# Expert routing on the vector engine: finer waits in the top-k search, the softmax normalisation and row offset moved into the search, two scratch tiles removed

A Trainium2 kernel in raw Bass, reviewed for correctness before it was run.

## The reference

~~~python
import jax, jax.numpy as jnp
from jax import lax
import numpy as np
D_MODEL = 1024
BATCH = 1
SEQ = 128
DEPTH = 2
DEC_BATCH = 1
DEC_SEQ = 512
PAST_LEN = 128
GRID_W = 64
N_MIXERS = 2
N_ATTN_LAYERS = (DEPTH + N_MIXERS - 1) // N_MIXERS
N_POOL_LAYERS = DEPTH // N_MIXERS
N_HEADS = 8
N_KV_HEADS = 2
HEAD_DIM = 128
GROUP = N_HEADS // N_KV_HEADS
QKV_DIM = (N_HEADS + 2 * N_KV_HEADS) * HEAD_DIM
ROPE_AXIS_DIM = HEAD_DIM // 2
ROPE_THETA = 10000.0
Q_BLOCK = 128
POOL_WINDOWS = (2, 4, 8, 16)
N_POOL_GROUPS = 4
POOL_GROUP_DIM = D_MODEL // N_POOL_GROUPS
PEER_HEADS = 8
PEER_N_KEYS = 128
PEER_N_EXPERTS = PEER_N_KEYS * PEER_N_KEYS
PEER_TOPK = 16
PEER_QUERY_DIM = 256
PEER_HALF = PEER_QUERY_DIM // 2
PEER_BLOCK = 128
EPS = 1e-6
kernel_name = "hybrid_dit_gqa_pool_peer_step"
def rmsnorm(x, g):
    xf = x.astype(jnp.float32)
    y = xf * lax.rsqrt(jnp.mean(xf * xf, axis=-1, keepdims=True) + EPS)
    return y.astype(x.dtype) * g
def adaln(cond, w, b):
    m = jax.nn.silu(cond) @ w + b
    return jnp.split(m, 6, axis=-1)
def modulate(x, g, shift, scale):
    return rmsnorm(x, g) * (1.0 + scale) + shift
def grid_rope_tables(n):
    rows = n // GRID_W
    row = jnp.repeat(jnp.arange(rows), GRID_W).astype(jnp.float32)
    col = jnp.tile(jnp.arange(GRID_W), rows).astype(jnp.float32)
    half = ROPE_AXIS_DIM // 2
    inv = jnp.power(ROPE_THETA, -jnp.arange(half, dtype=jnp.float32) / half)
    ar = row[:, None] * inv[None, :]
    ac = col[:, None] * inv[None, :]
    return (jnp.cos(ar), jnp.sin(ar), jnp.cos(ac), jnp.sin(ac))
def rotate(x, cos, sin):
    half = x.shape[-1] // 2
    cos = cos[:, None, :].astype(x.dtype)
    sin = sin[:, None, :].astype(x.dtype)
    x1, x2 = x[..., :half], x[..., half:]
    return jnp.concatenate([x1 * cos - x2 * sin, x1 * sin + x2 * cos], axis=-1)
def apply_rope2d(x, tables):
    cr, sr, cc, sc = tables
    return jnp.concatenate([rotate(x[..., :ROPE_AXIS_DIM], cr, sr),
                            rotate(x[..., ROPE_AXIS_DIM:], cc, sc)], axis=-1)
def qkv_proj(h, w_qkv, q_g, k_g):
    b, s, _ = h.shape
    qkv = h @ w_qkv
    nq = N_HEADS * HEAD_DIM
    nk = N_KV_HEADS * HEAD_DIM
    q = qkv[..., :nq].reshape(b, s, N_HEADS, HEAD_DIM)
    k = qkv[..., nq:nq + nk].reshape(b, s, N_KV_HEADS, HEAD_DIM)
    v = qkv[..., nq + nk:].reshape(b, s, N_KV_HEADS, HEAD_DIM)
    return rmsnorm(q, q_g), rmsnorm(k, k_g), v
def block_attention(q, k, v):
    b, s = q.shape[:2]
    nb = s // Q_BLOCK
    qb = q.reshape(b, nb, Q_BLOCK, N_KV_HEADS, GROUP, HEAD_DIM).transpose(1, 0, 2, 3, 4, 5)
    scale = HEAD_DIM ** -0.5
    def one(qi):
        sc = jnp.einsum('bqkgd,btkd->bkgqt', qi, k).astype(jnp.float32) * scale
        p = jax.nn.softmax(sc, axis=-1).astype(v.dtype)
        return jnp.einsum('bkgqt,btkd->bqkgd', p, v)
    o = lax.map(one, qb)
    return o.transpose(1, 0, 2, 3, 4, 5).reshape(b, s, N_HEADS * HEAD_DIM)
def pool_mixer(h, w, scale):
    b, s, _ = h.shape
    hf = h.astype(jnp.float32)
    t = jnp.arange(s)
    outs = []
    for j, win in enumerate(POOL_WINDOWS):
        xg = hf[..., j * POOL_GROUP_DIM:(j + 1) * POOL_GROUP_DIM]
        cs = jnp.concatenate([jnp.zeros((b, 1, POOL_GROUP_DIM), jnp.float32), jnp.cumsum(xg, axis=1)], axis=1)
        lo = jnp.clip(t - win // 2, 0, s)
        hi = jnp.clip(t + win // 2, 0, s)
        mean = (cs[:, hi] - cs[:, lo]) / (hi - lo).astype(jnp.float32)[None, :, None]
        outs.append((mean - xg).astype(h.dtype) @ w[j])
    return jnp.concatenate(outs, axis=-1) * scale
def peer(h, wq, keys, u, v):
    b, s, d = h.shape
    x = h.reshape(-1, d)
    t = x.shape[0]
    q = (x @ wq).reshape(t, PEER_HEADS, 2, PEER_HALF)
    sc = jnp.einsum('thpc,hpnc->thpn', q, keys).astype(jnp.float32)
    s_top, i_top = lax.top_k(sc, PEER_TOPK)
    cand = (s_top[:, :, 0, :, None] + s_top[:, :, 1, None, :]).reshape(t, PEER_HEADS, PEER_TOPK * PEER_TOPK)
    cs, ci = lax.top_k(cand, PEER_TOPK)
    i1 = jnp.take_along_axis(i_top[:, :, 0], ci // PEER_TOPK, axis=-1)
    i2 = jnp.take_along_axis(i_top[:, :, 1], ci % PEER_TOPK, axis=-1)
    idx = i1 * PEER_N_KEYS + i2
    g = jax.nn.softmax(cs, axis=-1).astype(h.dtype)
    nb = t // PEER_BLOCK
    xb = x.reshape(nb, PEER_BLOCK, d)
    ib = idx.reshape(nb, PEER_BLOCK, PEER_HEADS, PEER_TOPK)
    gb = g.reshape(nb, PEER_BLOCK, PEER_HEADS, PEER_TOPK)
    def one(args):
        xi, ii, gi = args
        a = jnp.einsum('thkd,td->thk', u[ii], xi)
        act = jax.nn.gelu(a, approximate=False) * gi
        return jnp.einsum('thk,thkd->td', act, v[ii])
    out = lax.map(one, (xb, ib, gb))
    return out.reshape(b, s, d)
def setup_inputs(seed: int = 0) -> dict:
    key = jax.random.key(seed)
    ks = jax.random.split(key, 24)
    f32 = jnp.float32
    nrm = lambda k, shp: jax.random.normal(k, shp, f32)
    return {
        "x_prompt": nrm(ks[0], (BATCH, SEQ, D_MODEL)),
        "x_sample": nrm(ks[1], (DEC_BATCH, DEC_SEQ, D_MODEL)),
        "cache_k": nrm(ks[2], (DEC_BATCH, N_ATTN_LAYERS, PAST_LEN, N_KV_HEADS, HEAD_DIM)),
        "cache_v": nrm(ks[3], (DEC_BATCH, N_ATTN_LAYERS, PAST_LEN, N_KV_HEADS, HEAD_DIM)),
        "c": nrm(ks[4], (DEC_BATCH, D_MODEL)),
        "c_ctx": nrm(ks[5], (D_MODEL,)),
        "ada_w": nrm(ks[6], (DEPTH, D_MODEL, 6 * D_MODEL)) * (0.5 * D_MODEL ** -0.5),
        "ada_b": nrm(ks[7], (DEPTH, 6 * D_MODEL)) * 0.02,
        "norm_mix_g": 1.0 + 0.1 * nrm(ks[8], (DEPTH, D_MODEL)),
        "norm_ffn_g": 1.0 + 0.1 * nrm(ks[9], (DEPTH, D_MODEL)),
        "final_norm_g": 1.0 + 0.1 * nrm(ks[10], (D_MODEL,)),
        "attn_w_qkv": nrm(ks[11], (N_ATTN_LAYERS, D_MODEL, QKV_DIM)) * D_MODEL ** -0.5,
        "attn_q_norm_g": 1.0 + 0.1 * nrm(ks[12], (N_ATTN_LAYERS, HEAD_DIM)),
        "attn_k_norm_g": 1.0 + 0.1 * nrm(ks[13], (N_ATTN_LAYERS, HEAD_DIM)),
        "attn_w_o": nrm(ks[14], (N_ATTN_LAYERS, N_HEADS * HEAD_DIM, D_MODEL)) * (N_HEADS * HEAD_DIM) ** -0.5,
        "pool_w": nrm(ks[15], (N_POOL_LAYERS, N_POOL_GROUPS, POOL_GROUP_DIM, POOL_GROUP_DIM)) * POOL_GROUP_DIM ** -0.5,
        "pool_scale": 1.0 + 0.1 * nrm(ks[16], (N_POOL_LAYERS, D_MODEL)),
        "peer_wq": nrm(ks[17], (DEPTH, D_MODEL, PEER_HEADS * PEER_QUERY_DIM)) * D_MODEL ** -0.5,
        "peer_keys": nrm(ks[18], (DEPTH, PEER_HEADS, 2, PEER_N_KEYS, PEER_HALF)) * PEER_HALF ** -0.5,
        "peer_u": nrm(ks[19], (DEPTH, PEER_N_EXPERTS, D_MODEL)) * D_MODEL ** -0.5,
        "peer_v": nrm(ks[20], (DEPTH, PEER_N_EXPERTS, D_MODEL)),
    }
def reference(x_prompt, x_sample, cache_k, cache_v, c, c_ctx, ada_w, ada_b, norm_mix_g, norm_ffn_g,
              final_norm_g, attn_w_qkv, attn_q_norm_g, attn_k_norm_g, attn_w_o, pool_w, pool_scale,
              peer_wq, peer_keys, peer_u, peer_v):
    x = x_prompt
    new_k_list = []
    new_v_list = []
    for i in range(DEPTH):
        sh1, sc1, g1, sh2, sc2, g2 = adaln(c_ctx, ada_w[i], ada_b[i])
        h = modulate(x, norm_mix_g[i], sh1, sc1)
        j = i // N_MIXERS
        if i % N_MIXERS == 0:
            q, k, v = qkv_proj(h, attn_w_qkv[j], attn_q_norm_g[j], attn_k_norm_g[j])
            new_k_list.append(k)
            new_v_list.append(v)
            mix = block_attention(q, k, v) @ attn_w_o[j]
        else:
            mix = pool_mixer(h, pool_w[j], pool_scale[j])
        x = x + g1 * mix
        h = modulate(x, norm_ffn_g[i], sh2, sc2)
        x = x + g2 * peer(h, peer_wq[i], peer_keys[i], peer_u[i], peer_v[i])
    y_prompt = rmsnorm(x, final_norm_g)
    new_k = jnp.stack(new_k_list, axis=1)
    new_v = jnp.stack(new_v_list, axis=1)
    x = x_sample
    tables = grid_rope_tables(x_sample.shape[1])
    for i in range(DEPTH):
        sh1, sc1, g1, sh2, sc2, g2 = [m[:, None, :] for m in adaln(c, ada_w[i], ada_b[i])]
        h = modulate(x, norm_mix_g[i], sh1, sc1)
        j = i // N_MIXERS
        if i % N_MIXERS == 0:
            q, k, v = qkv_proj(h, attn_w_qkv[j], attn_q_norm_g[j], attn_k_norm_g[j])
            q = apply_rope2d(q, tables)
            k = apply_rope2d(k, tables)
            k_all = jnp.concatenate([cache_k[:, j], k], axis=1)
            v_all = jnp.concatenate([cache_v[:, j], v], axis=1)
            mix = block_attention(q, k_all, v_all) @ attn_w_o[j]
        else:
            mix = pool_mixer(h, pool_w[j], pool_scale[j])
        x = x + g1 * mix
        h = modulate(x, norm_ffn_g[i], sh2, sc2)
        x = x + g2 * peer(h, peer_wq[i], peer_keys[i], peer_u[i], peer_v[i])
    y_sample = rmsnorm(x, final_norm_g)
    return (y_prompt, y_sample, new_k, new_v)
_drawn_inputs = setup_inputs
def setup_inputs(seed=0):
    import zlib
    import numpy as np
    out = dict(_drawn_inputs(seed))
    spreads = {}
    factors = {'attn_q_norm_g': 2.679}
    for name, (base, spread) in spreads.items():
        noise = np.random.default_rng([zlib.crc32(name.encode()), seed]).standard_normal(out[name].shape)
        drawn = base * np.exp(spread * noise) if base else spread * noise
        out[name] = __import__('jax').numpy.asarray(drawn.astype(out[name].dtype))
    for name, factor in factors.items():
        out[name] = (out[name] * factor).astype(out[name].dtype)
    return out
~~~

## The kernel before

This version passed the check below.

Parts that the change does not touch are left out, as marked.

~~~python
from contextlib import ExitStack
import numpy as np
import concourse.bass as bass
from concourse import mybir
ALU = mybir.AluOpType
ACT = mybir.ActivationFunctionType
AX = mybir.AxisListType
F32 = mybir.dt.float32
U32 = mybir.dt.uint32
P = 128
D = 1024
K = D // P
DEPTH = 2
TS, TP = 512, 128
T = TS + TP
TILES = T // P
SEGS = ((0, TS), (TS, T))
NH, NKV, HD = 8, 2, 128
KT = (P + TS) // P
SCALE = HD ** -0.5
EPS = 1e-6
WINDOWS = (2, 4, 8, 16)
PH, NKEY, TOPK = 8, 128, 16
HP = 2 * PH
BLOCKS = ((0, 1, 16), (1, 2, 8), (3, 4, 4), (7, 9, 2))
CANDS = sum(n * w for _, n, w in BLOCKS)
NCAND = CANDS - 1
NE = NKEY * NKEY
CH = 512
NADA = 6 * D // CH
NMIX = 2 * D // CH
PAD = 8
PW = PAD + TS + 2 * PAD + TP + PAD
PSEG = ((PAD, PAD + TS), (3 * PAD + TS, 3 * PAD + T))
LOWEST = -3.0e38
GT = 2
DT = TILES - GT
TD = DT * P
NG = GT * P
RING = 8
GROUP = 8
GROUPS = NKEY // GROUP
ITERS = GROUPS // 2
ROWS = NG // ITERS
PER = ROWS // GROUP
PAIRS = NKEY // 2
TB = 64
HOT = 4
SLOTS = 4
HALF = PH // 2
UNITS = 2 * TILES
CHUNKS = 4 * TILES
SCR = 3
F32R = mybir.dt.float32r
O_C = 0
O_B = O_C + 2 * K
O_G = O_B + DEPTH * 6 * K
O_H = O_G + 5 * K
O_PS = O_H + 2
N_SMALL = O_PS + K
C_ID, C_ONE, C_ROT, C_IO, C_SEL = 0, P, 2 * P, 3 * P, 4 * P
C_TH = C_SEL + 2
C_RT = C_TH + TOPK
N_RT = sum(w - 1 for w in WINDOWS)
N_CONST = C_RT + N_RT
CG = 4
CW = P // CG
ADA_FIRST = [(0, j) for j in range(NMIX)]
ADA_MID = [(0, j) for j in range(NMIX, 5 * D // CH)]
ADA_LATER = ([(0, j) for j in range(5 * D // CH, NADA)] + [(1, j) for j in range(5 * D // CH)],
             [(1, j) for j in range(5 * D // CH, NADA)])
def order_of_units():
    def norm(i):
        return [(("norm", i), "A"), (("ntok", i), "A"), (("nrow", i), "A")]
    def ada(some, i):
        return ([(("ada",) + some[i], "A")] if i < len(some) else []) + ([(("adat",) + some[i - 1], "A")] if i else [])
    o = []
# ... lines 78 to 114 left out
def route_order(L):
    late = [("ada",) + a for a in ADA_LATER[L]]
    done = []
    def next_ada():
        unit = late[len(done)]
        done.append(unit)
        return [unit] + ([("adat",) + done[-2][1:]] if len(done) > 1 else [])
    def queries(t, some):
        return [("wq", L, t, j) for j in some]
    o = queries(0, range(4)) + queries(1, range(4))
# ... lines 125 to 137 left out
def build(nc, ins, outs):
    xT_d, small_d, const_d, trig_d, ck_d, cv_d, ada_d, qkv_d, wo_d, pw_d, wq_d, keys_d, u_d, v_d, uT_d, vP_d = ins
    y_d, nk_d, nv_d = outs
    ORDER = order_of_units()
    A, Dn, Tn, Mn = {}, {}, {}, {}
    BEFORE, R, R_END = {}, {}, {}
# ... lines 144 to 157 left out
    STORES, LAST_LOAD = {}, {}
# ... lines 159 to 170 left out
    CN = {c[0]: n for n, c in enumerate(chunks)}
    with ExitStack() as ctx:
        def sb(name, shape, dt=F32, where=None):
            return (where or ctx).enter_context(nc.sbuf_tensor(name, shape, dt))
        def sem(name):
            return ctx.enter_context(nc.semaphore(name))
        bankA = [ctx.enter_context(nc.psum_tensor(f"bankA{i}", [P, 1024], F32)) for i in range(2)]
        bankD = [ctx.enter_context(nc.psum_tensor(f"bankD{i}", [P, 1024], F32)) for i in range(2)]
        gates_d = nc.dram_tensor("gates_scratch", [TD // TB, P, NKEY, TB], F32).ap()
# ... lines 180 to 200 left out
        with ExitStack() as front:
# ... lines 202 to 222 left out
            QT, OT = qT[:, 0:NH, :], qT[:, NH:2 * NH, :]
            PT = sq[:, :, :].rearrange("p k t -> p (k t)").rearrange("p (b j q) -> p b j q", b=2, j=KT)
            with ExitStack() as rt:
                gbuf = sb("gbuf", [P, 2, NKEY, TB], where=rt)
                hot = sb("hot", [P, SLOTS, 2, HOT, P], where=rt)
                mask = sb("mask", [P, 2, HALF, TOPK, TOPK], where=rt)
                sc = sb("sc", [P, SCR, 4, NKEY], where=rt)
                sc2 = sb("sc2", [P, 8, NKEY], where=rt)
                cand = sb("cand", [P, HALF, CANDS], where=rt)
                cand2 = sb("cand2", [P, HALF, CANDS], where=rt)
                top = sb("top", [P, 2, HALF, TOPK], where=rt)
                topi = sb("topi", [P, 2, HALF, TOPK], U32, where=rt)
                topf = sb("topf", [P, 2, HALF, TOPK], where=rt)
                csv = sb("csv", [P, HALF, TOPK], where=rt)
                csi = sb("csi", [P, HALF, TOPK], U32, where=rt)
                pick = sb("pick", [P, 3, HALF * TOPK], U32, where=rt)
                low4 = sb("low4", [P, 1], U32, where=rt)
                pickf = sb("pickf", [P, 2, HALF * TOPK], where=rt)
                i12 = sb("i12", [P, 2, 2, PH * TOPK], where=rt)
                gt = sb("gt", [P, 2, PH * TOPK], where=rt)
                gsum = sb("gsum", [P, PH], where=rt)
                pickT = sb("pickT", [P, 3, P], where=rt)
                qtok = sb("qtok", [P, CH], where=rt)
                qTt = sb("qTt", [P, CH], where=rt)
            with ExitStack() as pl:
                pads = sb("pads", [P, K, PW], where=pl)
                win2 = sb("win2", [P, 2, 2, PW], where=pl)
            with ExitStack() as dn:
                uraw = sb("uraw", [P, 2, 2 * D], where=dn)
                vraw = sb("vraw", [P, 2, 2 * D], where=dn)
                hh = sb("hh", [P, K, TD], F32R, where=dn)
                hl = sb("hl", [P, K, TD], F32R, where=dn)
                htok = sb("htok", [P, GT, D], where=dn)
# ... lines 256 to 263 left out
        ngp = TD // TB * 4 * TB
        gp = [wflat[:, i * ngp:(i + 1) * ngp].rearrange("p (b i t) -> p b i t", i=4, t=TB) for i in range(2)]
        rowsB = wflat[:, 2 * ngp:2 * ngp + (RING - TILES) * D].rearrange("p (r d) -> p r d", d=D)
        acc = wflat[:, 2 * K * CH - GT * D:2 * K * CH].rearrange("p (t d) -> p t d", d=D)
        hrows = hT[:, :, :].rearrange("p k t -> p (k t)").rearrange("p (r d) -> p r d", d=D)
        row_buf = [hrows[:, j, :] if j < TILES else rowsB[:, j - TILES, :] for j in range(RING)]
        own = [A[("nrow", 2 * L + 1)] % 2 for L in range(DEPTH)]
        ring = [[bankA[1 - own[L]][:, 512 * i:512 * (i + 1)] for i in range(2)] for L in range(DEPTH)]
        turned = [bankA[own[L]][:, 0:512] for L in range(DEPTH)]
        scored = [bankA[own[L]][:, 512:1024] for L in range(DEPTH)]
        htok_bank = [[bankA[own[L]], bankD[1]] for L in range(DEPTH)]
        iotap = bankD[0][:, 512:512 + P]
        ytok = uraw[:, :, :].rearrange("p s d -> p (s d)")[:, 0:DT * D].rearrange("p (t d) -> p t d", d=D)
        abank = [bankA[0][:, 512 * i:512 * i + TD] for i in range(2)]
        ybank = [bankA[1], bankD[0], bankD[1]]
        small_ready = sem("small_ready")
        in_ready = sem("in_ready")
        att_in = sem("att_in")
        keys_ready = sem("keys_ready")
        pads_zeroed = sem("pads_zeroed")
        chunk_ready = [sem(f"chunk_ready{i}") for i in range(2)]
        row_ready = [sem(f"row_ready{i}") for i in range(RING)]
        a_full = sem("a_full")
        a_free = sem("a_free")
        d_full = sem("d_full")
# ... lines 289 to 360 left out
        def _(sp):
# ... lines 362 to 386 left out
            def expert_loads(L):
                def group(g, last=False):
                    for p in range(GROUP // 2):
# ... lines 390 to 395 left out
                        if p % 2 and not last:
                            sp.wait_ge(wm_ready, q + (2 + 4))
                            load_gates(g * GROUP + (2 * p + 6), p // 2)
                sp.wait_ge(stored[0], 16 * ((L + 1) * DT + 1))
                for p in range(2):
                    load_u(L, p, p)
                for p in range(2):
                    load_v(L, p, p)
                sp.wait_ge(stored[1], 16 * ((L + 1) * DT + 1))
                sp.wait_ge(r_full, R_END[L])
                load_gates(0, 0)
# ... lines 407 to 413 left out
            for n, (name, last) in enumerate(chunks):
# ... lines 415 to 441 left out
                if n in LAST_LOAD:
                    L = LAST_LOAD[n]
# ... lines 444 to 452 left out
        def _(pool):
            pool.sem_inc(hotg_ready, 1)
            for L in range(DEPTH):
# ... lines 456 to 460 left out
                def pick_keys(s):
                    v, n = L * UNITS + s, L * (UNITS - 1) + s
                    pool.wait_ge(mask_ready, v + 1)
                    for c in range(2):
                        last = pool.tensor_tensor(
# ... lines 466 to 469 left out
                    m3 = mask[:, :, :, :, :].rearrange("p c t k a -> p (c t k) a")
                    pool.tensor_tensor(m3[:, :, 0:8], m3[:, :, 0:8], m3[:, :, 8:16], ALU.add).then_inc(mask_folded, 1)
                    pool.wait_ge(mask_folded, n * 2 + 1)
                    pool.tensor_tensor(m3[:, :, 0:4], m3[:, :, 0:4], m3[:, :, 4:8], ALU.add).then_inc(mask_folded, 1)
                    pool.wait_ge(mask_folded, n * 2 + 2)
                    pool.tensor_tensor(m3[:, :, 0:2], m3[:, :, 0:2], m3[:, :, 2:4], ALU.add).then_inc(mask_halved, 1)
                    pool.wait_ge(mask_halved, n + 1)
                    t, hf = divmod(s, 2)
# ... lines 478 to 482 left out
                def scale_hot(t):
                    pool.wait_ge(pickT_ready, t + 1 + L * DT)
                    with pool.Fori(0, P // HOT // SLOTS) as k:
                        for b in range(SLOTS):
                            pool.wait_ge(hot_ready, (t + L * DT) * (P // HOT) + k * SLOTS + (b + 1))
                            pool.sem_inc(pool_passed, 1)
                            t0 = k * SLOTS * HOT + b * HOT
                            pool.tensor_tensor(
                                hot[:, b, 0, :, :], hot[:, b, 0, :, :],
                                pickT[:, 2, bass.ds(t0, HOT)].unsqueeze(2).to_broadcast([P, HOT, P]),
                                ALU.mult).then_inc(hotg_ready, 1)
                def gather(table, slot, g):
                    pool.indirect_dma_start(
# ... lines 496 to 527 left out
        def _(act):
# ... lines 529 to 532 left out
            def turn_and_score(u):
                L = u // CHUNKS
                act.wait_ge(qT_full, u + 1)
                act.copy(qTt[:, :], turned[L]).then_inc(qT_copied, 1)
                if u >= SCR:
                    act.wait_ge(sc_used, u - SCR + 1)
                act.wait_ge(sc_full, u + 1)
                act.copy(sc[:, u % SCR, :, :], scored[L].rearrange("p (c n) -> p c n", n=NKEY)).then_inc(sc_copied, 1)
            def exponent(L, t):
                act.wait_ge(gexp_in, L * TILES + t + 1)
                act.activation(gt[:, t % 2, :], gt[:, t % 2, :], ACT.Exp).then_inc(gexp_out, 1)
            def keep_gates(L, t):
                for half in range(2):
                    n0 = ((L * DT + t) * 2 + half) * (TB // HOT)
                    act.wait_ge(stored[half], 16 * (L * DT + t + 1))
                    with act.Fori(0, TB // HOT // 2) as k:
                        for b in range(2):
# ... lines 550 to 553 left out
            def route(L):
                waiting = None
                for name in route_order(L):
                    kind = name[0]
                    if kind == "wq":
                        if waiting is not None:
                            turn_and_score(waiting)
                            if waiting == L * CHUNKS + 6:
# ... lines 562 to 573 left out
                    elif kind == "adat":
# ... lines 575 to 577 left out
                        act.copy(mod[:, name[1], j // 2, 4 * (j % 2):4 * (j % 2) + 4, :],
                                 ring[L][n % 2][:, 0:8].rearrange("p (m c) -> p m c", c=2)).then_inc(r_free, 1)
                    if waiting is not None:
                        turn_and_score(waiting)
                        waiting = None
                    if kind == "gates":
                        exponent(L, name[2] + 1)
                        keep_gates(L, name[2])
                    elif kind == "htok":
                        act.wait_ge(stored[1], 16 * ((L + 1) * DT + 1))
                        act.copy(hh[:, :, :], hT[:, :, 0:TD]).then_inc(split_h, 1)
                        for j in range(GT):
# ... lines 590 to 592 left out
            def experts(L):
# ... lines 594 to 625 left out
                group(GROUPS - 1, last=True)
                act.wait_ge(v_done, (L + 1) * NKEY + 2)
                act.copy(ytok[:, 0, :], ybank[0][:, :]).then_inc(yt_act, 1)
                act.copy(ytok[:, 2, :], ybank[2][:, :]).then_inc(yt_act, 1)
# ... lines 630 to 641 left out
            for name, cls in ORDER:
# ... lines 643 to 650 left out
                if kind == "norm":
                    i = name[1]
                    if i == 0:
                        act.wait_ge(in_ready, 32)
                        act.wait_ge(step, 1)
                    act.activation(actg[:, 0:1], epsb[:, 0:1], ACT.Sqrt)
                    for k in range(K):
# ... lines 658 to 698 left out
                    w = KT * P if name[1] % TILES < TILES - 1 else P
                    act.activation(prob[:, b, 0:w], bank[:, 0:w], ACT.Exp, bias=smx[:, b, 1:2],
                                   scale=SCALE, accum_out=smx[:, b, 2:3]).then_inc(a_free, 1)
                elif kind == "pv":
                    act.copy(OT[:, name[1], :], bank[:, 0:T]).then_inc(m_free, 1)
        @block.vector
        def _(v):
            steps = [0]
            def then(ins):
                steps[0] += 1
                ins.then_inc(step, 1)
                v.wait_ge(step, steps[0])
            def modulation(L, j0, j1, norms):
                bias = small[:, O_B + L * 6 * K:O_B + (L + 1) * 6 * K].rearrange("p (j k) -> p j k", j=6)
                last = ("adat", L, j1 * D // CH - 1)
                if last in Mn:
                    v.wait_ge(m_free, Mn[last] + 1)
                elif last in R:
                    v.wait_ge(r_free, R[last] + 1)
                else:
                    v.wait_ge(a_free, A[last] + 1)
                then(v.tensor_tensor(mod[:, L, j0:j1, :, :], mod[:, L, j0:j1, :, :],
                                     bias[:, j0:j1].unsqueeze(3).to_broadcast([P, j1 - j0, K, 2]), ALU.add))
                for n in norms:
                    g0 = O_G + (2 * L + n) * K
                    then(v.scalar_tensor_tensor(out=amod[:, L, n, :, :], in0=mod[:, L, 3 * n + 1, :, :], scalar=1.0,
                                                in1=small[:, g0:g0 + K].unsqueeze(2).to_broadcast([P, K, 2]),
                                                op0=ALU.add, op1=ALU.mult))
                if L == 1 and j0 == 0:
                    then(v.tensor_tensor(mod[:, L, 2, :, :], mod[:, L, 2, :, :],
                                         small[:, O_PS:O_PS + K].unsqueeze(2).to_broadcast([P, K, 2]), ALU.mult))
            def norm(i):
                L, n = divmod(i, 2)
                v.wait_ge(a_free, A[("ntok", i)] + 1)
                v.reciprocal(rstd[:, :], rstd[:, :]).then_inc(rstd_ready, 1)
                if i == 0:
                    modulation(0, 0, 2, (0,))
# ... lines 736 to 753 left out
            def attention():
                v.wait_ge(att_in, 48)
                def head_norm(s):
# ... lines 757 to 763 left out
                    v.scalar_tensor_tensor(out=qn[:, b, :], in0=qraw[:, b, 0:TS], scalar=g, in1=hstd[:, b, 0:TS],
                                           op0=ALU.mult, op1=ALU.mult).then_inc(qn_ready, 1)
                def rotary(s):
                    n = Dn[("rot", s)]
# ... lines 768 to 771 left out
                    v.wait_ge(d_full, n + 1)
                    v.tensor_tensor(ropes[:, 1, :], bankD[n % 2][:, 0:TS], trig[:, 1, :], ALU.mult).then_inc(d_free, 1)
                    v.wait_ge(d_free, n + 1)
                    dst = QT[:, s, 0:TS] if s < NH else kA[:, s - NH, P:KT * P]
                    v.tensor_tensor(dst, ropes[:, 0, :], ropes[:, 1, :], ALU.add).then_inc(rope_done, 1)
                for s in range(NH + NKV + 1):
                    if s < NH + NKV:
# ... lines 779 to 781 left out
                def row_max(n):
# ... lines 783 to 788 left out
                    v.tensor_scalar(smx[:, n % 2, 1:2], smx[:, n % 2, 0:1], -SCALE, None, ALU.mult
                                    ).then_inc(negmax_ready, 1)
                def normalise(n):
                    w = KT * P if n % TILES < TILES - 1 else P
                    v.wait_ge(a_free, A[("score", n)] + 1)
# ... lines 794 to 796 left out
                def keep_transposed(n):
# ... lines 798 to 801 left out
                    if t < TILES - 1:
                        v.tensor_copy(PT[:, h % 2, :, t * P:(t + 1) * P],
                                      bankD[0][:, 0:KT * P].rearrange("p (j q) -> p j q", q=P)).then_inc(t_free, 1)
                    else:
                        v.tensor_copy(PTp[:, h % 2, :], bankD[0][:, 0:P]).then_inc(t_free, 1)
                for n in range(NH * TILES + 2):
                    if n < NH * TILES:
# ... lines 809 to 816 left out
            def pooling():
                v.wait_ge(pads_zeroed, 1)
                edge = C_RT
                for j, win in enumerate(WINDOWS):
# ... lines 821 to 830 left out
                    for a, b in PSEG:
# ... lines 832 to 834 left out
                        for p0, n, c in sides:
                            last = v.tensor_tensor(cur[:, :, p0:p0 + n], cur[:, :, p0:p0 + n],
                                                   const[:, c:c + n].unsqueeze(1).to_broadcast([P, 2, n]), ALU.mult)
                    then(last)
                    edge += win - 1
                    for c, (a, b) in enumerate(SEGS):
                        q0, q1 = PSEG[c]
                        last = v.scalar_tensor_tensor(out=sq[:, 2 * j:2 * j + 2, a:b], in0=cur[:, :, q0 - half:q1 - half],
                                                      scalar=1.0 / win, in1=centre[:, :, q0:q1],
                                                      op0=ALU.mult, op1=ALU.subtract)
                    last.then_inc(pooled_ready, 1)
                    if j:
                        for m in (2 * j - 2, 2 * j - 1):
                            update(("pool", m), m, (1, 2))
                for m in (K - 2, K - 1):
                    update(("pool", m), m, (1, 2))
            def routing(L):
                by_tile = lambda x: x[:, :].rearrange("p (s t) -> p t s", t=GT)
                heads = lambda x: x.rearrange("p (h k) -> p h k", k=TOPK)
                def search(t, hf):
                    u0 = (L * TILES + t) * 4 + 2 * hf
                    s = L * UNITS + 2 * t + hf
                    for some in ((0,), (1,)) if t == 0 and hf == 0 else ((0, 1),):
                        sets = [(j, i, i % 2, 2 * j + i // 2) for j in some for i in range(4)]
                        for j in some:
                            v.wait_ge(sc_copied, u0 + j + 1)
                            for i in range(4):
                                last = v.max(top[:, i % 2, 2 * j + i // 2, 0:8], sc[:, (u0 + j) % SCR, i, :])
                        then(last)
                        for j, i, c, h in sets:
                            v.max_index(topi[:, c, h, 0:8], top[:, c, h, 0:8], sc[:, (u0 + j) % SCR, i, :])
                        for j, i, c, h in sets:
                            last = v.match_replace(out=sc2[:, 4 * j + i, :], in_to_replace=top[:, c, h, 0:8],
                                                   in_values=sc[:, (u0 + j) % SCR, i, :], imm_value=LOWEST)
                            if i == 3:
                                last.then_inc(sc_used, 1)
                        v.wait_ge(sc_used, u0 + some[-1] + 1)
                        for j, i, c, h in sets:
                            last = v.max(top[:, c, h, 8:16], sc2[:, 4 * j + i, :])
                        then(last)
                        for j, i, c, h in sets:
                            last = v.max_index(topi[:, c, h, 8:16], top[:, c, h, 8:16], sc2[:, 4 * j + i, :])
                    o = 0
                    for i0, ni, w in BLOCKS:
                        last = v.tensor_tensor(cand[:, :, o:o + ni * w].rearrange("p t (a b) -> p t a b", b=w),
                                               top[:, 0, :, i0:i0 + ni].unsqueeze(3).to_broadcast([P, HALF, ni, w]),
                                               top[:, 1, :, 0:w].unsqueeze(2).to_broadcast([P, HALF, ni, w]), ALU.add)
                        o += ni * w
                    then(last)
                    if s:
                        v.wait_ge(mask_scaled, s)
                    v.tensor_copy(topf[:, 1, :, :], topi[:, 1, :, :])
                    v.tensor_copy(topf[:, 0, :, 0:1], topi[:, 0, :, 0:1])
                    v.tensor_tensor(topf[:, 0, :, 1:TOPK], topi[:, 0, :, 1:TOPK], topi[:, 0, :, 0:TOPK - 1], ALU.subtract)
                    for h in range(HALF):
                        last = v.max(csv[:, h, 0:8], cand[:, h, 0:NCAND])
                    then(last)
                    for h in range(HALF):
                        v.max_index(csi[:, h, 0:8], csv[:, h, 0:8], cand[:, h, 0:NCAND])
                    for h in range(HALF):
                        last = v.match_replace(out=cand2[:, h, 0:NCAND], in_to_replace=csv[:, h, 0:8],
                                               in_values=cand[:, h, 0:NCAND], imm_value=LOWEST)
                    then(last)
                    for h in range(HALF):
                        last = v.max(csv[:, h, 8:16], cand2[:, h, 0:NCAND])
                    then(last)
                    for h in range(HALF):
                        last = v.max_index(csi[:, h, 8:16], csv[:, h, 8:16], cand2[:, h, 0:NCAND])
                    then(last)
                    ci = csi[:, :, :].rearrange("p t k -> p (t k)")
                    n = HALF * TOPK
                    v.tensor_copy(pickf[:, 0, :], ci)
                    then(v.tensor_scalar(pick[:, 0, :], ci, 4, None, ALU.logical_shift_right))
                    last = v.tensor_tensor(heads(gt[:, t % 2, hf * n:(hf + 1) * n]), csv[:, :, :],
                                           csv[:, :, 0:1].to_broadcast([P, HALF, TOPK]), ALU.subtract)
                    if hf:
                        last.then_inc(gexp_in, 1)
                    then(v.tensor_tensor(pick[:, 1, :], low4[:, :].to_broadcast([P, n]), pick[:, 0, :], ALU.logical_shift_right))
                    then(v.tensor_tensor(pick[:, 2, :], ci, pick[:, 1, :], ALU.bitwise_and))
                    if s:
                        v.wait_ge(mask_done, s)
                    v.tensor_tensor(mask[:, 0, :, :, :].rearrange("p t k a -> p (t k) a"),
                                    pickf[:, 0, :].unsqueeze(2).to_broadcast([P, n, TOPK]),
                                    first_of.unsqueeze(1).to_broadcast([P, n, TOPK]), ALU.is_ge)
                    then(v.tensor_copy(pickf[:, 1, :], pick[:, 2, :]))
                    v.tensor_tensor(mask[:, 1, :, :, :].rearrange("p t k a -> p (t k) a"),
                                    pickf[:, 1, :].unsqueeze(2).to_broadcast([P, n, TOPK]),
                                    iota[:, 0:TOPK].unsqueeze(1).to_broadcast([P, n, TOPK]), ALU.is_equal
                                    ).then_inc(mask_ready, 1)
                    v.wait_ge(mask_ready, s + 1)
                def normalise(t):
                    g3 = heads(gt[:, t % 2, :])
                    v.wait_ge(gexp_out, L * TILES + t + 1)
                    then(v.tensor_reduce(gsum[:, :], g3, AX.X, ALU.add))
                    then(v.reciprocal(gsum[:, :], gsum[:, :]))
                    out = g3 if t < DT else heads(by_tile(gate)[:, t - DT, :])
                    v.tensor_tensor(out, g3, gsum[:, :].unsqueeze(2).to_broadcast([P, PH, TOPK]), ALU.mult
                                    ).then_inc(routed, 1)
                def row_numbers(t):
                    i1, i2 = i12[:, t % 2, 0, :], i12[:, t % 2, 1, :]
                    v.wait_ge(mask_done, L * UNITS + 2 * t + 2)
                    then(v.tensor_scalar(i1, i1, float(L * NKEY), None, ALU.add))
                    v.scalar_tensor_tensor(out=by_tile(idx)[:, t - DT, :], in0=i1, scalar=float(NKEY), in1=i2,
                                           op0=ALU.mult, op1=ALU.add).then_inc(idx_ready, 1)
                def one_hots(t):
                    v.wait_ge(pickT_full, t + 1 + L * DT)
                    v.wait_ge(hotg_ready, (t + L * DT) * (P // HOT) + 1)
                    v.tensor_copy(pickT[:, :, :], bankD[0][:, 0:3 * P].rearrange("p (j t) -> p j t", j=3)
                                  ).then_inc(pickT_ready, 1)
                    v.wait_ge(pickT_ready, t + 1 + L * DT)
                    with v.Fori(0, P // HOT // SLOTS) as k:
                        for b in range(SLOTS):
                            n = (t + L * DT) * (P // HOT) + k * SLOTS + b
                            t0 = k * SLOTS * HOT + b * HOT
                            v.wait_ge(g_full, n + 1)
                            v.sem_inc(dve_passed, 1)
                            v.tensor_tensor(
                                hot[:, b, :, :, :],
                                pickT[:, 0:2, bass.ds(t0, HOT)].unsqueeze(3).to_broadcast([P, 2, HOT, P]),
                                iotap.unsqueeze(1).unsqueeze(1).to_broadcast([P, 2, HOT, P]), ALU.is_equal
                            ).then_inc(hot_ready, 1)
                    v.wait_ge(hot_ready, (t + 1 + L * DT) * (P // HOT))
                if L == 0:
                    v.wait_ge(out_done, 32)
                v.memset(low4[:, :], TOPK - 1)
                then(v.tensor_copy(iotap, iota))
                for t in range(TILES):
                    search(t, 0)
                    if t:
                        normalise(t - 1)
                    if t == TILES - 1:
                        row_numbers(t - 1)
                    search(t, 1)
                    if 1 <= t <= DT:
                        one_hots(t - 1)
                for c in range(2):
                    last = v.tensor_tensor(mask[:, c, :, :, :], mask[:, c, :, :, :],
                                           topf[:, c, :, :].unsqueeze(2).to_broadcast([P, HALF, TOPK, TOPK]), ALU.mult)
                last.then_inc(mask_scaled, 1)
                v.wait_ge(mask_scaled, (L + 1) * UNITS)
                t = TILES - 1
                for c in range(2):
                    last = v.tensor_reduce(heads(i12[:, t % 2, c, HALF * TOPK:PH * TOPK]), mask[:, c, :, :, :], AX.X, ALU.add)
                last.then_inc(mask_done, 1)
                row_numbers(t)
                normalise(t)
                v.wait_ge(idx_ready, (L + 1) * GT)
                v.wait_ge(routed, (L + 1) * TILES)
            def experts(L):
                def split_u(q, b, c):
                    v.wait_ge(uh_ready, q + 1)
                    v.tensor_tensor(ul[:, c, :], uraw[:, b, c * D:(c + 1) * D], uh[:, c, :].bitcast(F32), ALU.subtract
                                    ).then_inc(ul_ready, 1)
                def u_row(g, r):
# ... lines 989 to 993 left out
                def v_row(g, r):
# ... lines 995 to 997 left out
                    v.scalar_tensor_tensor(out=acc[:, r % GT, :], in0=row_buf[r % RING], scalar=a8[:, r:r + 1],
                                           in1=acc[:, r % GT, :], op0=ALU.mult, op1=ALU.add).then_inc(rows_free, 1)
                def group(g, row, last=False):
                    for c in range(GROUP):
# ... lines 1002 to 1005 left out
                        w3 = wt[:, c % 2, :].rearrange("p (b t) -> p b t", t=TB)
                        v.tensor_tensor(w3, w3, gp[c // 4][:, :, c % 4, :], ALU.mult).then_inc(wm_ready, 1)
                        v.wait_ge(vh_ready, q + 1)
                        v.tensor_tensor(vl[:, c % 2, :], vraw[:, b, c % 2 * D:(c % 2 + 1) * D],
                                        vh[:, c % 2, :].bitcast(F32), ALU.subtract).then_inc(vl_ready, 1)
                        v.wait_ge(wh_ready, q + 1)
                        v.tensor_tensor(wl[:, c % 2, :], wt[:, c % 2, :], wh[:, c % 2, :].bitcast(F32), ALU.subtract
# ... lines 1013 to 1018 left out
                        row(g, c * PER + 3)
                v.wait_ge(g_out, (L + 1) * DT * (P // HOT) + 2)
                v.sem_inc(dense_begun, 1)
                for c in range(2):
                    split_u(L * NKEY + c, 0, c)
                v.wait_ge(htok_ready, (L + 1) * GT)
                with v.Fori(0, ITERS) as g:
                    group(g, u_row)
                    v.wait_ge(rows_free, g * ROWS + (L * 2 * ITERS * ROWS + ROWS + RING))
                    v.tensor_copy(aval[:, bass.ds(g * ROWS, ROWS)], a8[:, :]).then_inc(step, 1)
                    v.wait_ge(step, g + (steps[0] + 1))
                    v.sem_inc(dve_passed, 1)
                steps[0] += ITERS
# ... lines 1032 to 1036 left out
                def v_group(g, last=False):
# ... lines 1038 to 1040 left out
                    v.tensor_copy(a8[:, :], actg[:, i0:i0 + ROWS] if last else actg[:, bass.ds(i0, ROWS)]
                                  ).then_inc(step, 1)
                    v.wait_ge(step, g - ITERS + (steps[0] + 1))
                    v.sem_inc(dve_passed, 1)
                    group(g, v_row, last)
# ... lines 1046 to 1050 left out
                if L == 0:
                    modulation(1, 0, 5, (0, 1))
                v.wait_ge(v_done, (L + 1) * NKEY + 2)
                v.tensor_copy(ytok[:, 1, :], ybank[1][:, :]).then_inc(yt_dve, 1)
                v.wait_ge(rows_free, RING + (L + 1) * 2 * NG)
# ... lines 1056 to 1078 left out
        def _(pe):
# ... lines 1080 to 1083 left out
            def turn(u):
                L = u // CHUNKS
# ... lines 1086 to 1091 left out
            def score(u):
                L = u // CHUNKS
                pe.wait_ge(keys_ready, 16 * (L + 1))
                pe.wait_ge(qT_copied, u + 1)
                if u:
                    pe.wait_ge(sc_copied, u)
                for i in range(4):
                    last = pe.matmul(scored[L][:, i * P:(i + 1) * P], qTt[:, i * P:(i + 1) * P], keys[:, 4 * (u % 4) + i, :],
# ... lines 1100 to 1112 left out
            def picks(L, t):
                if t == 0:
                    pe.wait_ge(d_free, Dn[("wo", K - 1) if L == 0 else ("pool", K - 1)] + 1)
                pe.wait_ge(routed, L * TILES + t + 1)
                pe.wait_ge(mask_done, L * UNITS + 2 * t + 2)
                if L * DT + t:
                    pe.wait_ge(pickT_ready, L * DT + t)
                pe.transpose(bankD[0][:, 0:P], i12[:, t % 2, 0, :], ident)
                pe.transpose(bankD[0][:, P:2 * P], i12[:, t % 2, 1, :], ident)
                pe.transpose(bankD[0][:, 2 * P:3 * P], gt[:, t % 2, :], ident).then_inc(pickT_full, 1)
            def route(L):
                waiting = None
                for name in route_order(L):
                    kind = name[0]
# ... lines 1127 to 1131 left out
                    if kind == "wq":
                        w = chunk(name)
                        t = name[2]
                        for k in range(K):
                            if t == 0 and name[3] == 0:
                                pe.wait_ge(h_ready, (1 + 2 * L) * K + k + 1)
                            last = pe.matmul(bank, hT[:, k, t * P:(t + 1) * P], w[:, k, :], start=k == 0, stop=k == K - 1)
                            if waiting is not None and k == 0:
                                turn(waiting)
                            if waiting is not None and k == 2:
                                score(waiting)
                        last.then_inc(r_full, 1)
# ... lines 1144 to 1155 left out
                    elif kind == "adat":
# ... lines 1157 to 1160 left out
                        last.then_inc(r_full, 1)
                    if waiting is not None:
                        turn(waiting)
                        score(waiting)
                        waiting = None
                    if kind == "gates":
                        gates(L, name[2])
                    elif kind == "htok":
                        pe.wait_ge(g_out, (L + 1) * DT * (P // HOT) + 2)
                        pe.wait_ge(sc_copied, (L + 1) * CHUNKS)
                        for j in range(GT):
                            for m in range(K):
# ... lines 1173 to 1367 left out
def kernel(x_prompt, x_sample, cache_k, cache_v, c, c_ctx, ada_w, ada_b, norm_mix_g, norm_ffn_g,
# ... lines 1369 to 1400 left out
    in_aps = [nc.dram_tensor("in_" + n, a.shape, F32, kind="ExternalInput").ap() for n, a in ins.items()]
    out_aps = [nc.dram_tensor("out_" + n, s, F32, kind="ExternalOutput").ap() for n, s in outs.items()]
# ... lines 1403 to 1409 left out
~~~

## The change

The routing search on the vector engine used to stop after each small batch of instructions until the whole batch had finished. The new version numbers each producer on `step` and waits only for the value that the next instruction needs, so independent work fills the latency. The previous tile's softmax normalisation and the first gathered tile's row numbers are threaded into the search. The layer offset is folded into the first key's base, the float copies of the picked indices are dropped, and the softmax sum moves to a spare PSUM corner.

~~~diff
--- before.py
+++ after.py
@@ -236,12 +236,10 @@
                 csv = sb("csv", [P, HALF, TOPK], where=rt)
                 csi = sb("csi", [P, HALF, TOPK], U32, where=rt)
                 pick = sb("pick", [P, 3, HALF * TOPK], U32, where=rt)
                 low4 = sb("low4", [P, 1], U32, where=rt)
-                pickf = sb("pickf", [P, 2, HALF * TOPK], where=rt)
                 i12 = sb("i12", [P, 2, 2, PH * TOPK], where=rt)
                 gt = sb("gt", [P, 2, PH * TOPK], where=rt)
-                gsum = sb("gsum", [P, PH], where=rt)
                 pickT = sb("pickT", [P, 3, P], where=rt)
                 qtok = sb("qtok", [P, CH], where=rt)
                 qTt = sb("qTt", [P, CH], where=rt)
             with ExitStack() as pl:
@@ -272,8 +270,9 @@
         turned = [bankA[own[L]][:, 0:512] for L in range(DEPTH)]
         scored = [bankA[own[L]][:, 512:1024] for L in range(DEPTH)]
         htok_bank = [[bankA[own[L]], bankD[1]] for L in range(DEPTH)]
         iotap = bankD[0][:, 512:512 + P]
+        gsum = bankD[0][:, 512 + P:512 + P + PH]
         ytok = uraw[:, :, :].rearrange("p s d -> p (s d)")[:, 0:DT * D].rearrange("p (t d) -> p t d", d=D)
         abank = [bankA[0][:, 512 * i:512 * i + TD] for i in range(2)]
         ybank = [bankA[1], bankD[0], bankD[1]]
         small_ready = sem("small_ready")
@@ -707,8 +706,12 @@
             def then(ins):
                 steps[0] += 1
                 ins.then_inc(step, 1)
                 v.wait_ge(step, steps[0])
+            def mark(ins):
+                steps[0] += 1
+                ins.then_inc(step, 1)
+                return steps[0]
             def modulation(L, j0, j1, norms):
                 bias = small[:, O_B + L * 6 * K:O_B + (L + 1) * 6 * K].rearrange("p (j k) -> p j k", j=6)
                 last = ("adat", L, j1 * D // CH - 1)
                 if last in Mn:
@@ -853,88 +856,114 @@
                 heads = lambda x: x.rearrange("p (h k) -> p h k", k=TOPK)
                 def search(t, hf):
                     u0 = (L * TILES + t) * 4 + 2 * hf
                     s = L * UNITS + 2 * t + hf
+                    found = [0] * 8
                     for some in ((0,), (1,)) if t == 0 and hf == 0 else ((0, 1),):
-                        sets = [(j, i, i % 2, 2 * j + i // 2) for j in some for i in range(4)]
-                        for j in some:
-                            v.wait_ge(sc_copied, u0 + j + 1)
-                            for i in range(4):
-                                last = v.max(top[:, i % 2, 2 * j + i // 2, 0:8], sc[:, (u0 + j) % SCR, i, :])
-                        then(last)
-                        for j, i, c, h in sets:
+                        sets = [(4 * j + i, j, i, i % 2, 2 * j + i // 2) for j in some for i in range(4)]
+                        seen, left = {}, {}
+                        for n, j, i, c, h in sets:
+                            if i == 0:
+                                v.wait_ge(sc_copied, u0 + j + 1)
+                            seen[n] = mark(v.max(top[:, c, h, 0:8], sc[:, (u0 + j) % SCR, i, :]))
+                        for n, j, i, c, h in sets:
+                            v.wait_ge(step, seen[n])
                             v.max_index(topi[:, c, h, 0:8], top[:, c, h, 0:8], sc[:, (u0 + j) % SCR, i, :])
-                        for j, i, c, h in sets:
-                            last = v.match_replace(out=sc2[:, 4 * j + i, :], in_to_replace=top[:, c, h, 0:8],
+                        for n, j, i, c, h in sets:
+                            last = v.match_replace(out=sc2[:, n, :], in_to_replace=top[:, c, h, 0:8],
                                                    in_values=sc[:, (u0 + j) % SCR, i, :], imm_value=LOWEST)
                             if i == 3:
                                 last.then_inc(sc_used, 1)
-                        v.wait_ge(sc_used, u0 + some[-1] + 1)
-                        for j, i, c, h in sets:
-                            last = v.max(top[:, c, h, 8:16], sc2[:, 4 * j + i, :])
-                        then(last)
-                        for j, i, c, h in sets:
-                            last = v.max_index(topi[:, c, h, 8:16], top[:, c, h, 8:16], sc2[:, 4 * j + i, :])
+                            else:
+                                left[n] = mark(last)
+                        for n, j, i, c, h in sets:
+                            if i == 3:
+                                v.wait_ge(sc_used, u0 + j + 1)
+                            else:
+                                v.wait_ge(step, left[n])
+                            seen[n] = mark(v.max(top[:, c, h, 8:16], sc2[:, n, :]))
+                        for n, j, i, c, h in sets:
+                            v.wait_ge(step, seen[n])
+                            found[n] = mark(v.max_index(topi[:, c, h, 8:16], top[:, c, h, 8:16], sc2[:, n, :]))
+                    if t == TILES - 1 and hf == 0:
+                        row_numbers(t - 1)
                     o = 0
                     for i0, ni, w in BLOCKS:
                         last = v.tensor_tensor(cand[:, :, o:o + ni * w].rearrange("p t (a b) -> p t a b", b=w),
                                                top[:, 0, :, i0:i0 + ni].unsqueeze(3).to_broadcast([P, HALF, ni, w]),
                                                top[:, 1, :, 0:w].unsqueeze(2).to_broadcast([P, HALF, ni, w]), ALU.add)
                         o += ni * w
-                    then(last)
+                    summed = mark(last)
                     if s:
                         v.wait_ge(mask_scaled, s)
+                    v.wait_ge(step, found[7])
                     v.tensor_copy(topf[:, 1, :, :], topi[:, 1, :, :])
-                    v.tensor_copy(topf[:, 0, :, 0:1], topi[:, 0, :, 0:1])
-                    v.tensor_tensor(topf[:, 0, :, 1:TOPK], topi[:, 0, :, 1:TOPK], topi[:, 0, :, 0:TOPK - 1], ALU.subtract)
+                    v.wait_ge(step, summed)
+                    most = [mark(v.max(csv[:, h, 0:8], cand[:, h, 0:NCAND])) for h in range(HALF)]
                     for h in range(HALF):
-                        last = v.max(csv[:, h, 0:8], cand[:, h, 0:NCAND])
-                    then(last)
+                        v.wait_ge(step, most[h])
+                        v.max_index(csi[:, h, 0:8], csv[:, h, 0:8], cand[:, h, 0:NCAND])
+                    rest = [mark(v.match_replace(out=cand2[:, h, 0:NCAND], in_to_replace=csv[:, h, 0:8],
+                                                 in_values=cand[:, h, 0:NCAND], imm_value=LOWEST)) for h in range(HALF)]
                     for h in range(HALF):
-                        v.max_index(csi[:, h, 0:8], csv[:, h, 0:8], cand[:, h, 0:NCAND])
+                        v.wait_ge(step, rest[h])
+                        most[h] = mark(v.max(csv[:, h, 8:16], cand2[:, h, 0:NCAND]))
                     for h in range(HALF):
-                        last = v.match_replace(out=cand2[:, h, 0:NCAND], in_to_replace=csv[:, h, 0:8],
-                                               in_values=cand[:, h, 0:NCAND], imm_value=LOWEST)
-                    then(last)
-                    for h in range(HALF):
-                        last = v.max(csv[:, h, 8:16], cand2[:, h, 0:NCAND])
-                    then(last)
-                    for h in range(HALF):
+                        v.wait_ge(step, most[h])
                         last = v.max_index(csi[:, h, 8:16], csv[:, h, 8:16], cand2[:, h, 0:NCAND])
-                    then(last)
+                    chosen = mark(last)
                     ci = csi[:, :, :].rearrange("p t k -> p (t k)")
                     n = HALF * TOPK
-                    v.tensor_copy(pickf[:, 0, :], ci)
-                    then(v.tensor_scalar(pick[:, 0, :], ci, 4, None, ALU.logical_shift_right))
                     last = v.tensor_tensor(heads(gt[:, t % 2, hf * n:(hf + 1) * n]), csv[:, :, :],
                                            csv[:, :, 0:1].to_broadcast([P, HALF, TOPK]), ALU.subtract)
                     if hf:
                         last.then_inc(gexp_in, 1)
-                    then(v.tensor_tensor(pick[:, 1, :], low4[:, :].to_broadcast([P, n]), pick[:, 0, :], ALU.logical_shift_right))
-                    then(v.tensor_tensor(pick[:, 2, :], ci, pick[:, 1, :], ALU.bitwise_and))
+                    before = t - 1 if t and not hf else None
+                    if before is not None:
+                        v.wait_ge(gexp_out, L * TILES + t)
+                        added = mark(v.tensor_reduce(gsum, heads(gt[:, before % 2, :]), AX.X, ALU.add))
+                    v.wait_ge(step, chosen)
+                    block = mark(v.tensor_scalar(pick[:, 0, :], ci, 4, None, ALU.logical_shift_right))
+                    if before is not None:
+                        v.wait_ge(step, added)
+                        turned_over = mark(v.reciprocal(gsum, gsum))
                     if s:
                         v.wait_ge(mask_done, s)
                     v.tensor_tensor(mask[:, 0, :, :, :].rearrange("p t k a -> p (t k) a"),
-                                    pickf[:, 0, :].unsqueeze(2).to_broadcast([P, n, TOPK]),
+                                    ci.unsqueeze(2).to_broadcast([P, n, TOPK]),
                                     first_of.unsqueeze(1).to_broadcast([P, n, TOPK]), ALU.is_ge)
-                    then(v.tensor_copy(pickf[:, 1, :], pick[:, 2, :]))
+                    v.wait_ge(step, block)
+                    width = mark(v.tensor_tensor(pick[:, 1, :], low4[:, :].to_broadcast([P, n]), pick[:, 0, :],
+                                                 ALU.logical_shift_right))
+                    if before is not None:
+                        v.wait_ge(step, turned_over)
+                        share(before)
+                    base = topf[:, 0, :, 0:1]
+                    if L and t >= DT:
+                        v.tensor_scalar(base, topi[:, 0, :, 0:1], float(L * NKEY), None, ALU.add)
+                    else:
+                        v.tensor_copy(base, topi[:, 0, :, 0:1])
+                    v.wait_ge(step, width)
+                    within = mark(v.tensor_tensor(pick[:, 2, :], ci, pick[:, 1, :], ALU.bitwise_and))
+                    v.tensor_tensor(topf[:, 0, :, 1:TOPK], topi[:, 0, :, 1:TOPK], topi[:, 0, :, 0:TOPK - 1], ALU.subtract)
+                    v.wait_ge(step, within)
                     v.tensor_tensor(mask[:, 1, :, :, :].rearrange("p t k a -> p (t k) a"),
-                                    pickf[:, 1, :].unsqueeze(2).to_broadcast([P, n, TOPK]),
+                                    pick[:, 2, :].unsqueeze(2).to_broadcast([P, n, TOPK]),
                                     iota[:, 0:TOPK].unsqueeze(1).to_broadcast([P, n, TOPK]), ALU.is_equal
                                     ).then_inc(mask_ready, 1)
-                    v.wait_ge(mask_ready, s + 1)
+                def share(t):
+                    g3 = heads(gt[:, t % 2, :])
+                    out = g3 if t < DT else heads(by_tile(gate)[:, t - DT, :])
+                    v.tensor_tensor(out, g3, gsum.unsqueeze(2).to_broadcast([P, PH, TOPK]), ALU.mult
+                                    ).then_inc(routed, 1)
                 def normalise(t):
-                    g3 = heads(gt[:, t % 2, :])
                     v.wait_ge(gexp_out, L * TILES + t + 1)
-                    then(v.tensor_reduce(gsum[:, :], g3, AX.X, ALU.add))
-                    then(v.reciprocal(gsum[:, :], gsum[:, :]))
-                    out = g3 if t < DT else heads(by_tile(gate)[:, t - DT, :])
-                    v.tensor_tensor(out, g3, gsum[:, :].unsqueeze(2).to_broadcast([P, PH, TOPK]), ALU.mult
-                                    ).then_inc(routed, 1)
+                    then(v.tensor_reduce(gsum, heads(gt[:, t % 2, :]), AX.X, ALU.add))
+                    then(v.reciprocal(gsum, gsum))
+                    share(t)
                 def row_numbers(t):
                     i1, i2 = i12[:, t % 2, 0, :], i12[:, t % 2, 1, :]
                     v.wait_ge(mask_done, L * UNITS + 2 * t + 2)
-                    then(v.tensor_scalar(i1, i1, float(L * NKEY), None, ALU.add))
                     v.scalar_tensor_tensor(out=by_tile(idx)[:, t - DT, :], in0=i1, scalar=float(NKEY), in1=i2,
                                            op0=ALU.mult, op1=ALU.add).then_inc(idx_ready, 1)
                 def one_hots(t):
                     v.wait_ge(pickT_full, t + 1 + L * DT)
@@ -959,15 +988,12 @@
                 v.memset(low4[:, :], TOPK - 1)
                 then(v.tensor_copy(iotap, iota))
                 for t in range(TILES):
                     search(t, 0)
-                    if t:
-                        normalise(t - 1)
-                    if t == TILES - 1:
-                        row_numbers(t - 1)
                     search(t, 1)
                     if 1 <= t <= DT:
                         one_hots(t - 1)
+                v.wait_ge(mask_ready, (L + 1) * UNITS)
                 for c in range(2):
                     last = v.tensor_tensor(mask[:, c, :, :, :], mask[:, c, :, :, :],
                                            topf[:, c, :, :].unsqueeze(2).to_broadcast([P, HALF, TOPK, TOPK]), ALU.mult)
                 last.then_inc(mask_scaled, 1)
~~~

## The check

The check is the build for the chip, then a run in the instruction-level simulator with its race detector on. The run must end, and the outputs must be finite and agree with the reference within bounds. The ways it can end:

A. it passes
B. a data race: two accesses to the same memory (SBUF, PSUM or DRAM) that nothing orders, a PSUM bank conflict among them
C. a semaphore race: a wait that different increments can meet, or an increment or clear that is not ordered with a wait and can change what the wait sees
D. deadlock or hang: instructions wait on each other for ever, whether the build finds the cycle, the simulator stops, or the run times out
E. NaN or inf turns up in an output or on the way
F. wrong values: finite, but they differ from the reference by more than the check allows
G. a read of memory that was never written or still holds another tile's data, or an access out of bounds
H. the build refuses the kernel: no space, an operand or instruction that the hardware rules do not allow, or a check of the builder such as low-precision accumulation
I. the chip stops the program with an error

## The review, before the run

**`step` counts.** `mark` and `then` both add one to `steps[0]` and one increment, and only the vector engine raises `step`. Its instructions complete in order, and the old code relied on this too: one `sc_used` increment covered four `match_replace`. A wait for `seen[n]` with later marks in flight is therefore unambiguous. The expert loops use `steps[0]` after the marks. The total is about 50 per search over 20 searches, close to the 1032 that `rows_free` already reaches.

**Read after write in `search`.**
- `max_index` waits for `seen[n]`. By the time the `match_replace` loop starts, every `seen` has been waited for.
- The second `max` waits for `left[n]`, or for `sc_used` at `u0 + j + 1` when `i == 3`.
- `cand` reads `top` after the wait on the last `seen`. `topf` reads `topi` after `found[7]`.
- `csv`, `cand2` and `csi` are covered by `summed`, `most`, `rest` and `chosen`.
- `pick` goes `block`, `width`, `within`, each waited for before its reader.

**The dropped `v.wait_ge(mask_ready, s + 1)`.** The `topf` difference and the second mask compare may still run when the next search starts. That search first writes only `top`. Its first write to `topi` follows `wait_ge(step, seen[0])`, a later instruction, so both have finished. After the last search, `v.wait_ge(mask_ready, (L + 1) * UNITS)` protects the vector engine's own scaling of `mask` by `topf`.

**Pool.** `mask` is rewritten after `mask_done >= s`. All `topf` writes follow `mask_scaled >= s` and precede the `mask_ready` increment. Both are as before.

**Deadlock on `gexp_out`.** The wait now comes before unit 2t's `mask_ready`.
- For t = 2 to 4, ACT runs `exponent(L, t - 1)` before `keep_gates(L, t - 2)`. The vector engine has already finished `one_hots(t - 2)`: 32 batches through four slots, which cannot end unless ACT is inside `keep_gates`.
- For t = 1, the exponent of tile 0 appears to follow chunk 6. That chunk needs `sc_used >= 4`, raised in search(0,1). Even chunk 7 would need only 5, raised before the new wait.

`row_numbers(3)` inside search(4,0) waits for `mask_done` at 8 plus the layer offset, the value that same search awaits again further on.

**`gsum` in PSUM.** Columns 640 to 647 of `bankD[0]` share the second bank with `iotap` (512 to 639). `picks` writes columns 0 to 383, the other bank, and `htok` uses `bankA` and `bankD[1]`. The `ybank` writes come only after the vector engine has left routing. The gates cannot use this bank, because `iotap` must survive them. Each instruction has at most one PSUM input, as the Trainium skill's PSUM page requires, and the writes are fp32. Reduce, reciprocal and `share` are separated by `added` and `turned_over`.

**`gt` reuse.** `gt[t % 2]` is rewritten after `one_hots(t - 2)`, which waited for `pickT_full`, so the transposes have read it.

**Layer offset.** The old code added `L * NKEY` to `i1`. The new code adds it to the first entry of `topf[:, 0]`, whose mask is always one if `first_of` starts at zero, as the old base entry needed. It applies only for `L and t >= DT`, the tiles that use `row_numbers`; the one-hot tiles keep bare keys. Numbers below 32768 are exact.

**Dtypes.** `ci` and `pick[:, 2, :]` are uint32 compared with fp32 constants. The Trainium skill's VectorE page says integers are converted to fp32. The existing `topi` subtraction, which gives negative fp32 differences, already depends on this. Values stay below 65.

**Layout.** Removing `pickf` and `gsum` moves `i12` through `qTt` down by about 544 bytes, in a stack that shares space with `dn`. `gbuf` (64 KiB) exactly covers `uraw`, `vraw`, `hh`, `hl` and `htok`, the early writes, and does not move. The rest of `dn`, `uh` apart, should start after the vector engine has waited for `g_out` and raised `dense_begun`. This overlay deserves the least trust, since part of the allocation is not shown; the mixed-dtype compares come next.

Chances: A 86%, B 4%, C 1%, D 3%, E 1%, F 2%, G 1%, H 2%, I 0%.

Forecast: A

## The result

The version passed the check. It also gave the right result on a Trainium2 chip.

## Why

The version passed the check with the race detector on, and it gave the right result on a Trainium2 chip. No earlier try and no run with a part left out is shown. The reasons below are therefore read from the code, and every slip named is not run.

**Finer waits.** `mark` returns the running count, and consumers wait for their producer's number or a later one. The first `max_index` waits for `seen[n]`. The second `max` waits for `left[n]`, or for `sc_used` at `u0 + j + 1` where the fourth `match_replace` raised that semaphore instead. The Trainium skill's VectorE page says a read after a write on this engine can be stale without a semaphore, so each consumer is put behind a wait that covers its producer. Dropping `v.wait_ge(step, block)`, for example, would leave only program order, with a mask compare in between, from the write of `pick[:, 0, :]` to the shift that reads it.

**Counts.** In the lines shown only the vector engine raises `step`. A search adds 47 marks, or 49 when it also sums and inverts for the previous tile. The expert loops start from `steps[0]`, so their waits include the marks. A mark that raised `step` without raising `steps[0]` would let later waits pass early.

**Reuse across searches.** The closing wait on `mask_ready` is gone from `search`. The next search writes `top` at once, and its last reader, the `cand` sums, finished under `summed`. `sc2` was last read under `found[7]`, `cand` under `rest` and `cand2` under `chosen`. `topi` is first written after `seen[0]` of the new search, which comes after the old `topf` difference in program order. `csv`, `csi`, `pick` and `gsum` are written again only behind still later waits.

After the last search no such distance exists, because the vector engine itself multiplies `mask` by `topf`. `v.wait_ge(mask_ready, (L + 1) * UNITS)` orders that. Without it no wait would stand between the mask compare and the multiplication.

**Pool handover.** `v.wait_ge(mask_scaled, s)` precedes every `topf` write, and `v.wait_ge(mask_done, s)` precedes the `mask` writes. Both `topf` writes that were moved later still come before the increment of `mask_ready`.

**The earlier wait on `gexp_out`.** For tiles 2 to 4, the vector engine waits in `search(t, 0)`, after `one_hots(t - 2)` in code order. ACT runs `exponent(L, t - 1)` just before `keep_gates(L, t - 2)`, so in the lines shown nothing behind the vector engine's wait is needed first. An order with the exponent after `keep_gates(L, t - 1)` would hang, since those gates need `one_hots(t - 1)`, which comes later in the vector engine's code.

**`gsum` in PSUM.** Columns 640 to 647 of `bankD[0]` lie beyond `iotap` (512 to 639) and in another bank than the transposes in columns 0 to 383. The sum is fp32, and `share` takes only this one operand from PSUM. A place below column 512 would have shared a bank with `picks`.

**Layer offset.** It is added to the base difference under `if L and t >= DT`. Assuming `first_of` begins at zero, that base is always selected, so `i1` gains exactly `L * NKEY`. Adding it for every tile would push the first one-hot keys of layer 1 beyond 127, where `iotap` matches nothing.

**Not settled.** The pass shows that the smaller `rt` stack does no harm, but not which line orders it, since part of the allocation and of the tensor engine's code is left out. The float copies proved unnecessary as a whole; no run isolates one uint32 operand.

## On a chip

The race detector looks for unordered accesses, a PSUM bank conflict among them, but a simulator pass is not a run at the chip's own timing. Here a chip run also gave the right result, so the uint32 compares and the PSUM sum hold there for the inputs used. How many runs or inputs were tried is not shown.

## The review in hindsight

The review forecast A, and that was right. The step that decided it was the work on the removed barrier: "Its first write to `topi` follows `wait_ge(step, seen[0])`, a later instruction, so both have finished." It was joined to the finding that the one place without such distance received its own wait. The `gexp_out` order was also worked out against ACT's code, not just counted.

There is one real gap. For reuse by the next search the review followed only `top`, `topi`, `topf`, `mask` and `gt`. `sc2`, `csv`, `csi`, `pick` and `gsum` are also written again without the old closing wait. The printed lines close these too: `found[7]` covers `sc2`, and later waits in the next search cover the others.

The layout of the shared stack was rightly named as the least certain place. The result supports it, though the lines left out keep the ordering from being read directly.

## What to carry to other kernels

When batch waits are replaced by waits on single producers, check two things: that each reader comes behind a wait or an explicit drain that covers its own writer, and that every buffer which the removed barrier protected from the next trip is written again behind one that covers its last reader. Look hardest at the last trip, where the following code may use the buffer at once. When a wait on another engine moves earlier, list what that engine must do first and confirm that none of it lies behind the wait. When scratch moves into PSUM, find its bank as well as its columns: another engine's access to the same bank and quadrant must be ordered with it even where the columns differ.
